# A change to a kernel

A Trainium2 kernel in Tile. Each change is traced through the code before it is run; then its result is given, and at the end why.

## The inputs

From the reference program:

~~~python
D_MODEL = 1024
BATCH = 1
SEQ = 512
DEPTH = 1
MEM_LEN = 256
A_HEADS = 8
A_HEAD_DIM = 64
A_WIDTH = A_HEADS * A_HEAD_DIM
MOBA_BLOCK = 256
MOBA_TOPK = 3
Q_BLOCK = 128
G_HEADS = 4
G_WIDTH = D_MODEL - A_WIDTH
G_HEAD_V = G_WIDTH // G_HEADS
G_KEY_WIDTH = G_WIDTH // 2
G_HEAD_K = G_KEY_WIDTH // G_HEADS
G_GATE_RANK = 16
G_GATE_NORM = 16.0
G_CHUNK = 64
MIX_WIDTH = A_WIDTH + G_WIDTH
IN_SPLITS = (A_WIDTH, A_WIDTH, A_WIDTH, G_KEY_WIDTH, G_KEY_WIDTH, G_WIDTH, G_GATE_RANK, G_WIDTH)
IN_COLS = 3 * A_WIDTH + 2 * G_KEY_WIDTH + G_WIDTH + G_GATE_RANK + G_WIDTH
X_HEADS = 4
X_HEAD_DIM = D_MODEL // X_HEADS
D_FF = 4 * D_MODEL
RP_BUCKETS = 32
RP_MAX_DIST = 128
EPS = 1e-6
kernel_name = "hybrid_moba_gla_xattn_block"
_drawn_inputs = setup_inputs
def setup_inputs(seed: int = 0) -> dict:
    key = jax.random.key(seed)
    ks = jax.random.split(key, 20)
    def nrm(k, shape, scale):
        return jax.random.normal(k, shape, jnp.float32) * scale
    def gain(k, shape):
        return 1.0 + 0.05 * jax.random.normal(k, shape, jnp.float32)
    L = DEPTH
    return {
        "x": nrm(ks[0], (BATCH, SEQ, D_MODEL), 1.0),
        "mem": nrm(ks[1], (BATCH, MEM_LEN, D_MODEL), 1.0),
        "rp_table": nrm(ks[2], (RP_BUCKETS, A_HEADS), 0.5),
        "norm_mix": gain(ks[3], (L, D_MODEL)),
        "w_in": nrm(ks[4], (L, D_MODEL, IN_COLS), D_MODEL ** -0.5),
        "w_gate_up": nrm(ks[5], (L, G_GATE_RANK, G_KEY_WIDTH), G_GATE_RANK ** -0.5),
        "b_gate": nrm(ks[6], (L, G_KEY_WIDTH), 0.1),
        "g_norm": gain(ks[7], (L, G_HEAD_V)),
        "w_out": nrm(ks[8], (L, MIX_WIDTH, D_MODEL), MIX_WIDTH ** -0.5),
        "norm_xattn": gain(ks[9], (L, D_MODEL)),
        "norm_mem": gain(ks[10], (L, D_MODEL)),
        "w_xq": nrm(ks[11], (L, D_MODEL, D_MODEL), D_MODEL ** -0.5),
        "w_xkv": nrm(ks[12], (L, D_MODEL, 2 * D_MODEL), D_MODEL ** -0.5),
        "w_xo": nrm(ks[13], (L, D_MODEL, D_MODEL), D_MODEL ** -0.5),
        "norm_mlp": gain(ks[14], (L, D_MODEL)),
        "w_up": nrm(ks[15], (L, D_MODEL, D_FF), D_MODEL ** -0.5),
        "w_down": nrm(ks[16], (L, D_FF, D_MODEL), D_FF ** -0.5),
        "norm_final": gain(ks[17], (D_MODEL,)),
    }
def setup_inputs(seed=0):
    import zlib
    import numpy as np
    out = dict(_drawn_inputs(seed))
    spreads = {}
    factors = {'b_gate': 2.946, 'norm_xattn': 8.0, 'norm_mem': 7.622, 'norm_mlp': 6.148}
    for name, (base, spread) in spreads.items():
        noise = np.random.default_rng([zlib.crc32(name.encode()), seed]).standard_normal(out[name].shape)
        drawn = base * np.exp(spread * noise) if base else spread * noise
        out[name] = __import__('jax').numpy.asarray(drawn.astype(out[name].dtype))
    for name, factor in factors.items():
        out[name] = (out[name] * factor).astype(out[name].dtype)
    return out
~~~

## The kernel

This version passes the check below. Parts that the changes do not touch are left out, as marked.

~~~python
import math
from contextlib import ExitStack
import concourse.bass as bass
import concourse.tile as tile
from concourse import mybir
from concourse.masks import make_identity
from concourse._compat import with_exitstack
F16 = mybir.dt.float16
F32 = mybir.dt.float32
I32 = mybir.dt.int32
AF = mybir.ActivationFunctionType
ALU = mybir.AluOpType
AX = mybir.AxisListType
P = 128
T = 512
M = 256
KT = 8
EPS = 1e-6
NEG = -1e30
SW = 64.0
SA = 16.0
SP = 4096.0
SH = 1.0 / 16
NDIST = 384
LOOK = 3
LOOK_MLP = 5
LOOK_MEM = 6
UP = (
# ... lines 29 to 35 left out
):
    nc = tc.nc
    PE, ACT, DVE, POOL = nc.tensor, nc.scalar, nc.vector, nc.gpsimd
    PSUM = bass.MemoryType.PSUM
    ctx.enter_context(tc.manual_schedule(engines={mybir.EngineType.PE}))
    ACT.preload_act_table_set("natural_log_exp_and_others")
    pc = ctx.enter_context(tc.tile_pool(name="pc", bufs=1))
    pw = ctx.enter_context(tc.tile_pool(name="pw", bufs=1))
    pa = ctx.enter_context(tc.tile_pool(name="pa", bufs=8))
    pst = ctx.enter_context(tc.tile_pool(name="pst", bufs=2))
    psum = ctx.enter_context(tc.tile_pool(name="psum", bufs=1, space=PSUM))
    pdr = ctx.enter_context(tc.tile_pool(name="pdr", bufs=1, space=bass.MemoryType.DRAM))
    def bank(tag, bufs, name):
        return psum.tile([P, 512], F32, tag=tag, bufs=bufs, name=name)
    def gbank(name):
        return bank("pg", 3, name)
    def sbank(name):
        return bank("ps", 5, name)
    csb = pc.tile([P, 352], F32, name="csb")
    mks = [csb[:, 32 * i:32 * i + 32] for i in range(3)]
    wgu = csb[:, 96:352]
    gsb = pc.tile([P, 48], F32, name="gsb")
    nc.sync.dma_start(gsb, gains)
    ones = pc.tile([P, P], F32, name="ones")
    POOL.memset(ones, 1.0)
    ident = pc.tile([P, P], F32, name="ident")
    make_identity(nc, ident)
    one_c = ones[:, 0:1]
    eps_c = pc.tile([P, 1], F32, name="eps_c")
    POOL.memset(eps_c, EPS)
    gneg = pc.tile([P, 48], F32, name="gneg")
    DVE.tensor_scalar(gneg, gsb, -0.5, None, op0=ALU.mult)
    G_MIX, G_X, G_MEM, G_MLP, G_FIN, G_BG, G_GN = 0, 8, 16, 24, 32, 40, 42
    class Weights:
        def __init__(self):
            self.order = []
            self.done = 0
            self.tiles = {}
        def add(self, key, src, width=1024):
            self.order.append((key, src, width))
        def stage(self, width=1024):
            return pw.tile([P, width], F32, tag="wst", bufs=5, name=f"wst{self.done}")
        def load(self, src, width=1024):
            stg = self.stage(width)
            nc.sync.dma_start(stg, src)
            return stg
        def pieces(self, n):
# ... lines 83 to 85 left out
            wt = pw.tile([P, 2, width], F16, tag="whl", bufs=10, name=f"whl{self.done}")
# ... lines 87 to 95 left out
        def ahead(self, upto):
            while self.done < min(upto, len(self.order)):
                key, src, _ = self.order[self.done]
                if key[0] == "mem":
                    self.done += 1
                    src(self.load)
                    continue
                for _ in self.pieces(1):
                    pass
        def get(self, key, look=LOOK):
            pos = next(i for i, o in enumerate(self.order) if o[0] == key) if key not in self.tiles else self.tiles[key][0]
            self.ahead(pos + 1 + look)
            return self.tiles[key][1]
        def add_unit(self, m, j):
            a = {}
            def plain(r, c):
                def f():
                    a[r, c] = self.load(w_down[4 * (m + 4 * (r - 1)) + j + 2 * (c - 1)])
                    return a[r, c]
                return f
            def s3():
                a[2, 1] = plain(2, 1)()
                DVE.tensor_tensor(a[1, 1], a[1, 1], a[2, 1], op=ALU.subtract)
                return a[1, 1]
            def s1():
                a[2, 2] = plain(2, 2)()
                DVE.tensor_tensor(a[2, 1], a[2, 1], a[2, 2], op=ALU.add)
                return a[2, 1]
            def s2():
                DVE.tensor_tensor(a[1, 1], a[2, 2], a[1, 1], op=ALU.subtract)
                return a[1, 1]
            def s4():
                DVE.tensor_tensor(a[1, 2], a[1, 2], a[1, 1], op=ALU.subtract)
                return a[1, 2]
# ... lines 130 to 134 left out
            def plain():
                a["x"] = self.load(w_up[f])
                return a["x"]
            def s3():
                a["y"] = self.load(w_up[f + 16])
                DVE.tensor_tensor(a["x"][:, x1], a["x"][:, x1], a["y"][:, x1], op=ALU.subtract)
                return a["x"][:, x1]
            def s1():
                DVE.tensor_tensor(a["y"][:, x1], a["y"][:, x1], a["y"][:, x2], op=ALU.add)
                return a["y"]
            def s24():
                DVE.tensor_tensor(a["x"][:, x1], a["y"][:, x2], a["x"][:, x1], op=ALU.subtract)
                DVE.tensor_tensor(a["x"][:, x2], a["x"][:, x2], a["x"][:, x1], op=ALU.subtract)
                return a["x"]
# ... lines 149 to 156 left out
    W = Weights()
# ... lines 158 to 176 left out
    for n in (3, 7, 9, 10, 11):
        W.add(("tt", n), w_tt[n])
    for nm, ap in (("out", w_out), ("xq", w_xq), ("xo", w_xo)):
        for n in range(8):
            W.add((nm, n), ap[n])
    for j in range(2):
        for g in UP[j]:
# ... lines 184 to 188 left out
        for m in range(4):
            W.add_unit(m, j)
    def gemm_steps(ps, key, act, c0=0, c1=T, kts=range(8), start=True, stop=True, base=0, look=LOOK, **kw):
        wt = W.get(key, look).rearrange("p s (k c) -> p s k c", k=8)
        kts = list(kts)
        for i, kt in enumerate(kts):
            a = act[base + kt]
            st, sp = start and i == 0, stop and i == len(kts) - 1
            PE.matmul(ps, wt[:, 0, kt, :], a[:, 0, c0:c1], start=st, stop=False, **kw)
            PE.matmul(ps, wt[:, 0, kt, :], a[:, 1, c0:c1], start=False, stop=False, **kw)
            PE.matmul(ps, wt[:, 1, kt, :], a[:, 0, c0:c1], start=False, stop=sp, **kw)
            yield
    def gemm(*a, **k):
        for _ in gemm_steps(*a, **k):
            pass
    def gemm_tok_steps(ps, keys, act, t0, look=LOOK):
        ws = [W.get(k, look).rearrange("p s (k c) -> p s k c", k=2) for k in keys]
        for kt in range(8):
            w = ws[kt // 2]
            a = act[kt]
            st, sp = kt == 0, kt == 7
            PE.matmul(ps, a[:, 0, t0:t0 + P], w[:, 0, kt % 2, :], start=st, stop=False)
            PE.matmul(ps, a[:, 0, t0:t0 + P], w[:, 1, kt % 2, :], start=False, stop=False)
            PE.matmul(ps, a[:, 1, t0:t0 + P], w[:, 0, kt % 2, :], start=False, stop=sp)
            yield
    class Fill:
        def __init__(self):
            self.q = []
        def add(self, *gens):
            self.q.extend(gens)
        def __call__(self, n):
            while n > 0 and self.q:
                try:
                    next(self.q[0])
                    n -= 1
                except StopIteration:
                    self.q.pop(0)
        def until(self, left):
            while len(self.q) > left:
                self(1)
        def drain(self):
            self(1 << 30)
    fill = Fill()
    def split(dst_h, dst_l, src, scale):
        ACT.activation(dst_h, src, AF.Copy, scale=scale)
        DVE.scalar_tensor_tensor(dst_l, src, scale, dst_h, op0=ALU.mult, op1=ALU.subtract)
    def rstd_neg2(ssq, n, dim, nm, out=None):
        y = pst.tile([P, 512], F32, tag="ny", bufs=1, name=f"y{nm}")[:, :n]
        w = pst.tile([P, 512], F32, tag="nw", bufs=2, name=f"w{nm}")[:, :n]
        ACT.activation(w, ssq, AF.Ln, scale=1.0 / dim)
        ACT.activation(y, w, AF.Exp, scale=-0.5)
        ACT.activation(w, y, AF.Square)
        DVE.scalar_tensor_tensor(w, ssq, 1.0 / dim, w, op0=ALU.mult, op1=ALU.mult)
        o = w if out is None else out
        DVE.scalar_tensor_tensor(o, w, 3.0, y, op0=ALU.subtract, op1=ALU.mult)
        return o
    rstds = {}
    def norm_steps(xs, n, gcol, dst, c0, ssq, nm, inplace=False, keep=None):
        w = rstds[nm] = rstd_neg2(ssq, n, 1024, nm)
        for kt in range(8):
            y = xs[kt] if inplace else keep[kt] if keep else pst.tile([P, 256], F32, tag="yn", bufs=4, name=f"yn{nm}_{kt}")
            DVE.scalar_tensor_tensor(y, xs[kt], gneg[:, gcol + kt:gcol + kt + 1], w, op0=ALU.mult, op1=ALU.mult)
            split(dst[kt][:, 0, c0:c0 + n], dst[kt][:, 1, c0:c0 + n], y, SA)
            yield
    def norm_split(*a, **k):
        for _ in norm_steps(*a, **k):
            pass
    class SumSq:
        def __init__(self, acc, name):
            self.acc, self.n, self.name, self.i = acc, acc.shape[1], name, 0
        def add(self, src, eng=None):
            def square(dst):
                if eng is None:
                    ACT.activation(dst, src, AF.Square)
                else:
                    eng.tensor_tensor(dst, src, src, op=ALU.mult)
            if self.i == 0:
                square(self.acc)
            else:
                sq = pst.tile([P, 512], F32, tag="sq", bufs=2, name=f"sq{self.name}_{self.i}")[:, :self.n]
                square(sq)
                E = POOL if self.name[0] == "f" else DVE
                if self.i == 1:
                    E.tensor_scalar(self.acc, self.acc, 1024 * EPS / P, None, op0=ALU.add)
                E.tensor_tensor(self.acc, self.acc, sq, op=ALU.add)
            self.i += 1
        def total(self, last=None, between=None):
            ps = sbank(f"ssq{self.name}")[:, :self.n]
            PE.matmul(ps, ones, self.acc, start=True, stop=last is None)
            if last is not None:
                if between is not None:
                    between()
                sq = pst.tile([P, 512], F32, tag="sq", bufs=2, name=f"sq{self.name}_l")[:, :self.n]
                DVE.tensor_tensor(sq, last, last, op=ALU.mult)
                PE.matmul(ps, ones, sq, start=False, stop=True)
            return ps
    def sums(name, *parts):
        acc = pst.tile([P, 512], F32, tag="acc", bufs=1, name=f"acc{name}")
        return [SumSq(acc[:, a:b], f"{name}{a}") for a, b in parts]
    HALVES = ((0, T // 2), (T // 2, T))
    sx = ExitStack()
    px = sx.enter_context(tc.tile_pool(name="px", bufs=1, side="right"))
    kx = [px.tile([P, 2, M], F16, name=f"kx{n}") for n in range(8)]
    vx = [px.tile([P, 2, 1024], F16, name=f"vx{n}") for n in range(2)]
    sm = ExitStack()
    pm = sm.enter_context(tc.tile_pool(name="pm", bufs=1, side="right"))
    mixf = [pm.tile([P, T], F32, name=f"mix{n}") for n in range(8)]
    mix = [m.bitcast(F16).rearrange("p (s t) -> p s t", s=2) for m in mixf]
    s1 = ExitStack()
    p1 = s1.enter_context(tc.tile_pool(name="p1", bufs=1))
    SX = 4.0
    IX = -0.5 / (SW * SX)
    act0 = [pa.tile([P, 2, T], F16, tag="act", name=f"act0_{k}") for k in range(8)]
    wx = p1.tile([P, T], F32, name="wx")
    wxt = pc.tile([P, 4], F32, name="wxt")
    gx = pc.tile([P, 8], F32, name="gx")
    DVE.tensor_scalar(gx, gsb[:, G_MIX:G_MIX + 8], SX, None, op0=ALU.mult)
    s2 = ExitStack()
    pg = s2.enter_context(tc.tile_pool(name="pgla", bufs=1, reuse_waits="tile"))
    def tmp(nm):
        return p1.tile([P, T], F32, tag="yx", bufs=3, name=nm)
    warm = tmp("warm").bitcast(F16)[:, :T]
    DVE.memset(warm, 0.0)
    psw = gbank("warm")
    for _ in range(10):
        PE.matmul(psw, warm[:, 0:P], warm, start=True, stop=True)
    gq, gk, vg, va = {}, {}, [None] * 4, [None] * 4
    xf = [p1.tile([P, T], F32, tag="qk" if k < 6 else "va", bufs=6 if k < 6 else 4, name=f"xf{k}") for k in range(8)]
    accs = [pst.tile([P, 512], F32, tag=t, bufs=n, name=f"accx{i}") for i, (t, n) in enumerate((("acc", 1), ("nw", 2)))]
    gps = [(sbank if i < 3 else gbank)(f"g{i}") for i in range(4)]
    for j in range(4):
        for i, _ in enumerate(W.pieces(2)):
            k = 2 * j + i
            nc.sync.dma_start(xf[k], x_t[:, k, :])
            ACT.activation(act0[k][:, 0, :], xf[k], AF.Copy, scale=gx[:, k:k + 1])
            DVE.scalar_tensor_tensor(act0[k][:, 1, :], xf[k], gx[:, k:k + 1], act0[k][:, 0, :], op0=ALU.mult, op1=ALU.subtract)
            acc = accs[k // 4]
            sq = acc if k % 4 == 0 else pst.tile([P, 512], F32, tag="sq", bufs=2, name=f"sqx{k}")
            ACT.activation(sq, xf[k], AF.Square)
            if k == 0:
                POOL.tensor_scalar(acc, acc, 1024 * EPS / P, None, op0=ALU.add)
            elif k % 4:
                DVE.tensor_tensor(acc, acc, sq, op=ALU.add)
    nc.sync.dma_start(csb, consts)
    for j in range(4):
        w = W.tiles["gqk", j][1].rearrange("p s (k n c) -> p s k n c", k=2, n=4)
        for i in range(2):
            x = act0[2 * j + i]
            for n, ps in enumerate(gps):
                for a, b in ((0, 0), (0, 1), (1, 0)):
                    PE.matmul(ps, w[:, a, i, n, :], x[:, b, :], start=(j == 0 and i == 0 and a == 0 and b == 0),
                              stop=(j == 3 and i == 1 and a == 1), skip_group_check=True)
            if (j, i) == (3, 0):
                tot = sbank("ssx")
                for m, acc in enumerate(accs):
                    PE.matmul(tot, ones, acc, start=m == 0, stop=m == 1)
                rstd_neg2(tot, T, 1024, "x", wx)
    W.ahead(7)
    def evict(dst, ps, scale):
        DVE.scalar_tensor_tensor(dst, ps, scale * IX, wx, op0=ALU.mult, op1=ALU.mult)
    for n, ps in enumerate(gps):
        t = (gq, gk)[n % 2][n // 2] = pg.tile([P, T], F32, name=f"gqk{n}")
        evict(t, ps, (0.125, 1.0)[n % 2])
    IS = 1.0 / (SW * SA)
    rmask = tmp("rmask")
    POOL.memset(rmask, 1.0)
    POOL.memset(rmask.rearrange("p (n t) -> p n t", t=P)[:, :, 0:1], 0.0)
    psg = gbank("glr")
    wg = W.get("glr").rearrange("p s (k c) -> p s k c", k=8)
    for i in range(2):
        for a, b in ((0, 0), (0, 1), (1, 0)):
            for j in range(4):
                kt = 2 * j + i
                PE.matmul(psg[32 * j:32 * j + 32, :], wg[:, a, kt, :], act0[kt][:, b, :],
                          start=(i == 0 and a == 0 and b == 0), stop=(i == 1 and a == 1),
                          tile_position=(0, 32 * j), skip_group_check=True)
    glr = pg.tile([P, T], F32, tag="gz", bufs=5, name="glr")
    evict(glr, psg, 1.0)
    def v3(t, s):
        return t.rearrange("p (n t) -> p n t", t=s)
    def vg_steps(t):
        ps = gbank(f"vg{t}")
        yield from gemm_tok_steps(ps, [("vg", j) for j in range(4)], act0, t * P, 5)
        vg[t] = pg.tile([P, 512], F32, name=f"vgs{t}")
        ACT.activation(vg[t], ps, AF.Copy, scale=wxt[:, t:t + 1])
    def va_steps(t):
        ps = gbank(f"va{t}")
        yield from gemm_tok_steps(ps, [("va", j) for j in range(4)], act0, t * P)
        va[t] = p1.tile([P, 2, 512], F16, tag="va", bufs=4, name=f"vas{t}")
        split(va[t][:, 0, :], va[t][:, 1, :], ps, wxt[:, t:t + 1])
    aq, ak = {}, {}
    def qk_steps(p):
        for lst, col, sc in ((aq, 0, 0.125), (ak, 4, 1.0)):
            ps = gbank(f"qk{col + p}")
            yield from gemm_steps(ps, ("tt", col + p), act0)
            nm = f"qks{col + p}"
            lst[p] = p1.tile([P, 2, T], F16, tag="qk", bufs=6, name=nm) if p < 3 else pt.tile([P, 2, T], F16, name=nm)
            y = tmp(f"qkf{col + p}")
            evict(y, ps, SA * sc)
            split(lst[p][:, 0, :], lst[p][:, 1, :], y, 1.0)
    SM = 4.0
    EM = -0.5 * SA / (SW * SM)
    actm = [mix[k // 2][:, k % 2, :].rearrange("p (s t) -> p s t", s=2) for k in range(8)]
    gmem = pc.tile([P, 8], F32, name="gmem")
    DVE.tensor_scalar(gmem, gsb[:, G_MEM:G_MEM + 8], SM, None, op0=ALU.mult)
    wmt = pc.tile([P, 2], F32, name="wmt")
    wm = pg.tile([P, M], F32, name="wm")
    accm = pst.tile([P, 512], F32, tag="acc", bufs=1, name="accm")
    def mem_half(j):
        def f(load):
# ... lines 399 to 403 left out
            for i in range(2):
# ... lines 405 to 408 left out
                else:
                    sq = pst.tile([P, 512], F32, tag="sq", bufs=2, name=f"sqm{j}{i}")
                    ACT.activation(sq, mf, AF.Square)
                    DVE.tensor_tensor(accm, accm, sq, op=ALU.add)
        return f
    mem.extend(mem_half(j) for j in range(2))
    def memsum_steps():
        psm = sbank("ssm")[:, :M]
        PE.matmul(psm, ones, accm[:, :M], start=True, stop=False)
        PE.matmul(psm, ones, accm[:, M:], start=False, stop=True)
        rstd_neg2(psm, M, 1024, "m", wm)
        yield
    def memrow_steps():
        pw_ = sbank("wmt")
        for t in range(2):
            PE.transpose(pw_[:, t * P:t * P + P], wm[:, t * P:t * P + P], ident)
        DVE.tensor_scalar(wmt, pw_.rearrange("p (n t) -> p n t", t=P)[:, :2, 0], EM, None, op0=ALU.mult)
        yield
    def xk_steps(n):
        ps = gbank(f"xk{n}")[:, :M]
        for i, _ in enumerate(gemm_steps(ps, ("xk", n), actm, c1=M, look=LOOK_MEM)):
            if i % 2:
                yield
        kf = pst.tile([P, M], F32, tag="yn", bufs=4, name=f"kf{n}")
        DVE.scalar_tensor_tensor(kf, ps, EM, wm, op0=ALU.mult, op1=ALU.mult)
        split(kx[n][:, 0, :], kx[n][:, 1, :], kf, 1.0)
    def xv_steps(c, t):
        ps = gbank(f"xv{c}{t}")
        yield from gemm_tok_steps(ps, [("xv", 4 * c + j) for j in range(4)], actm, t * P, LOOK_MEM)
        cs = slice(c * 512, c * 512 + 512)
        split(vx[t][:, 0, cs], vx[t][:, 1, cs], ps, wmt[:, t:t + 1])
    def rg_steps(h):
        ps = gbank(f"rg{h}")
        yield from gemm_steps(ps, ("tt", 8 + h), act0)
        x = tmp(f"rgx{h}")
        e, u = (pst.tile([P, 512], F32, tag=t, bufs=2, name=f"rg{t}{h}") for t in ("sq", "nw"))
        evict(x, ps, 1.0)
        ACT.activation(e, x, AF.Exp, scale=-1.0)
        DVE.tensor_scalar(e, e, 1e30, None, op0=ALU.min)
        ACT.activation(u, e, AF.Ln, bias=one_c)
        ACT.activation(u, u, AF.Exp, scale=-1.0)
        DVE.scalar_tensor_tensor(e, e, 1.0, u, op0=ALU.add, op1=ALU.mult)
        DVE.scalar_tensor_tensor(u, e, 2.0, u, op0=ALU.subtract, op1=ALU.mult)
# ... lines 452 to 454 left out
    class Gla:
        def zl(self, nm):
            return pg.tile([P, T], F32, tag="gz", bufs=5, name=f"{nm}_{self.pr}")
        def __init__(self, pr):
            self.pr = pr
            bg = gsb[:, G_BG + pr:G_BG + pr + 1]
            psz = sbank(f"z{pr}")
            PE.matmul(psz, wgu[:, pr * P:pr * P + P], glr, start=True, stop=True)
            g = self.g = pg.tile([P, T], F32, tag="gg", bufs=1, name=f"g{pr}")
            DVE.tensor_scalar(g, psz, bg, 0.0, op0=ALU.add, op1=ALU.min)
            e = pg.tile([P, T], F32, tag="ge", bufs=1, name=f"e{pr}")
# ... lines 466 to 469 left out
            b = self.b = pg.tile([P, T], F32, tag="gb", bufs=2, name=f"b{pr}")
# ... lines 471 to 473 left out
        def dref(self, src, s, ref, nm):
            d = pg.tile([P, T], F32, tag="gd", bufs=2, name=f"{nm}_{self.pr}")
            n = T // s
            DVE.tensor_tensor(v3(d, s), v3(src, s), v3(src, s)[:, :, ref:ref + 1].to_broadcast([P, n, s]), op=ALU.subtract)
            return d
        def prep_fine(self):
            q, k = gq[self.pr], gk[self.pr]
            d = self.dref(self.g, 8, 3, "dF")
            qF, kF = self.zl("qF"), self.zl("kF")
            ACT.activation(qF, d, AF.Exp, scale=1.0 / 16)
            ACT.activation(kF, d, AF.Exp, scale=-1.0 / 16)
            DVE.tensor_tensor(qF, qF, q, op=ALU.mult)
            DVE.tensor_tensor(kF, kF, k, op=ALU.mult)
            return kF, qF
        def prep_level(self, s):
            q, k = gq[self.pr], gk[self.pr]
            d = self.dref(self.b, 2 * s, s - 1, f"d{s}")
            dv, qv, kv = v3(d, 2 * s), v3(q, 2 * s), v3(k, 2 * s)
            if s <= 16:
                qz, kz = self.zl(f"qz{s}"), self.zl(f"kz{s}")
                POOL.memset(v3(qz, 2 * s)[:, :, :s], 0.0)
                POOL.memset(v3(kz, 2 * s)[:, :, s:], 0.0)
            else:
                qz = kz = self.zl(f"z{s}")
            qzv, kzv = v3(qz, 2 * s), v3(kz, 2 * s)
            ACT.activation(qzv[:, :, s:], dv[:, :, s:], AF.Exp, scale=1.0 / 16)
            ACT.activation(kzv[:, :, :s], dv[:, :, :s], AF.Exp, scale=-1.0 / 16)
            DVE.tensor_tensor(qzv[:, :, s:], qzv[:, :, s:], qv[:, :, s:], op=ALU.mult)
            DVE.tensor_tensor(kzv[:, :, :s], kzv[:, :, :s], kv[:, :, :s], op=ALU.mult)
            return kz, qz
        def banks(self):
            self.psl = [sbank(f"psL{self.pr}{hh}") for hh in range(2)]
        def small(self, off, kq):
            kk, qq = kq
            for J in range(4):
                for m in range(4):
                    for hh in range(2):
                        r, c = slice(64 * hh, 64 * hh + 64), J * P + 32 * m
                        PE.matmul(self.psl[hh][32 * m:32 * m + 32, off + J * 32:off + J * 32 + 32], kk[r, c:c + 32],
                                  qq[r, c:c + 32], start=True, stop=True,
                                  tile_position=(64 * hh, 32 * m), skip_group_check=True)
        def mid(self, z):
            for J in range(4):
                for m in range(2):
                    for hh in range(2):
                        r, c, o = slice(64 * hh, 64 * hh + 64), J * P + 64 * m, 384 + J * 32
                        PE.matmul(self.psl[hh][64 * m:64 * m + 32, o:o + 32], z[r, c:c + 32],
                                  z[r, c + 32:c + 64], start=True, stop=True,
                                  tile_position=(64 * hh, 64 * m), skip_group_check=True)
        def large(self, z):
            ps64 = sbank(f"ps64_{self.pr}")
            for J in range(4):
                for hh in range(2):
                    r, c = slice(64 * hh, 64 * hh + 64), J * P
                    PE.matmul(ps64[r, J * 64:J * 64 + 64], z[r, c:c + 64], z[r, c + 64:c + 128],
                              start=True, stop=True, tile_position=(64 * hh, 64 * hh), skip_group_check=True)
            adg = self.adg = pg.tile([P, 8, P], F32, tag="adg", bufs=1, name=f"adg{self.pr}")
            POOL.memset(adg, 0.0)
            ac = pg.tile([P, 8, 32], F32, tag="ac", bufs=1, name=f"ac{self.pr}")
            for hh in range(2):
                a4 = ac[:, 4 * hh:4 * hh + 4, :]
                d4 = adg[:, 4 * hh:4 * hh + 4, :]
                mb = [mk.unsqueeze(1).to_broadcast([P, 4, 32]) for mk in (mks[0], mks[1].bitcast(I32), mks[2].bitcast(I32))]
                p4 = [self.psl[hh][:, o:o + P].rearrange("p (n t) -> p n t", t=32) for o in (0, 128, 256, 384)]
                DVE.tensor_tensor(a4, p4[0], mb[0], op=ALU.mult)
                DVE.copy_predicated(a4, mb[1], p4[1])
                DVE.copy_predicated(a4, mb[2], p4[2])
                for m in range(2):
                    r = slice(64 * m, 64 * m + 32)
                    ACT.copy(d4[r, :, 64 * m + 32:64 * m + 64], p4[3][r, :, :])
                ACT.copy(d4[0:64, :, 64:128], ps64[64 * hh:64 * hh + 64, 0:256].rearrange("p (n t) -> p n t", t=64))
            for m in range(4):
                r = slice(32 * m, 32 * m + 32)
                DVE.tensor_copy(adg[r, :, r], ac[r, :, :])
        def prep_cross(self):
            q, k, b = gq[self.pr], gk[self.pr], self.b
            kc = self.kc = self.zl("kc")
            d = self.dref(b, P, P - 1, "dc")
            ACT.activation(kc[:, :384], d[:, :384], AF.Exp, scale=-1.0 / 16)
            DVE.tensor_tensor(kc[:, :384], kc[:, :384], k[:, :384], op=ALU.mult)
            et = self.et = pg.tile([P, 4], F32, tag="et", bufs=1, name=f"et{self.pr}")
            ACT.activation(et, v3(b, P)[:, :, P - 1], AF.Exp, scale=1.0 / 16)
            qb = self.qb = self.zl("qb")
            ACT.activation(qb[:, :384], b[:, 128:512], AF.Exp, scale=1.0 / 16)
            DVE.tensor_tensor(qb[:, :384], qb[:, :384], q[:, 128:512], op=ALU.mult)
        def keys(self):
            ps = sbank(f"kT{self.pr}")
            for J in range(3):
                PE.transpose(ps[:, J * P:J * P + P], self.kc[:, J * P:J * P + P], ident)
            self.kT = pg.tile([P, 384], F32, tag="kT", bufs=1, name=f"kT{self.pr}")
            ACT.copy(self.kT, ps[:, 0:384])
        def states(self):
            ps = sbank(f"st{self.pr}")
            for J in range(3):
                for hh in range(2):
                    h = 2 * self.pr + hh
                    PE.matmul(ps[64 * hh:64 * hh + 64, J * P:J * P + P], self.kT[:, J * P + 64 * hh:J * P + 64 * hh + 64],
                              vg[J][:, h * P:h * P + P], start=True, stop=True,
                              tile_position=(0, 64 * hh), skip_group_check=True)
            st = self.st = pg.tile([P, 384], F32, tag="st", bufs=1, name=f"st{self.pr}")
            ACT.copy(st[:, 0:P], ps[:, 0:P])
            for J in (1, 2):
                c = slice(J * P, J * P + P)
                DVE.scalar_tensor_tensor(st[:, c], st[:, J * P - P:J * P], self.et[:, J:J + 1], ps[:, c], op0=ALU.mult, op1=ALU.add)
        def outp(self):
            self.po = [sbank(f"go{2 * self.pr + hh}") for hh in range(2)]
            for hh in range(2):
                h = 2 * self.pr + hh
                for J in range(4):
                    PE.matmul(self.po[hh][:, J * P:J * P + P], vg[J][:, h * P:h * P + P], self.adg[:, hh * 4 + J, :],
                              start=J == 0, stop=False, skip_group_check=True)
            for J in range(1, 4):
                for hh in range(2):
                    r = slice(64 * hh, 64 * hh + 64)
                    PE.matmul(self.po[hh][:, J * P:J * P + P], self.st[r, J * P - P:J * P], self.qb[r, J * P - P:J * P],
                              start=False, stop=J == 3, skip_group_check=True)
            self.sq = []
            for hh in range(2):
                sq = pg.tile([P, T], F32, tag="gd", bufs=2, name=f"gsq{2 * self.pr + hh}")
                ACT.activation(sq, self.po[hh], AF.Square)
                self.sq.append(sq)
        def norm(self, hh):
            h = 2 * self.pr + hh
            pv = sbank(f"gss{h}")
            PE.matmul(pv, ones, self.sq[hh], start=True, stop=True)
            v = pg.tile([P, T], F32, tag="gd", bufs=2, name=f"gv{h}")
            ACT.activation(v, pv, AF.Identity, bias=eps_c, scale=1.0 / (P * SA * SA))
            w = rstd_neg2(v, T, 1.0, f"g{h}")
            DVE.scalar_tensor_tensor(mixf[4 + h], self.po[hh], gneg[:, G_GN:G_GN + 1], w, op0=ALU.mult, op1=ALU.mult)
    oh = pst.tile([P, 512], F32, tag="acc", bufs=1, name="oh")[0:33, :NDIST]
    nc.sync.dma_start(oh, onehot)
    rpt = pc.tile([33, 8], F32, name="rpt")
    POOL.memset(rpt, 1.0)
    nc.sync.dma_start(rpt[0:32, :], rp)
    psb = sbank("bv")
    PE.matmul(psb[0:8, 0:NDIST], rpt, oh, start=True, stop=True)
    bvec = pst.tile([P, 512], F32, tag="sq", bufs=2, name="bvec")[0:8, :NDIST]
    DVE.tensor_copy(bvec, psb[0:8, 0:NDIST])
    bscr1 = pdr.tile([8, NDIST], F32, name="bscr1")
    nc.gpsimd.dma_start(bscr1, bvec)
    bscr = pdr.tile([8, P, T], F32, name="bscr")
    nc.gpsimd.dma_start(
        bass.AP(tensor=bscr.tensor, offset=bscr.offset, ap=[[P * T, 8], [T + 1, P], [1, NDIST]]),
        bass.AP(tensor=bscr1.tensor, offset=bscr1.offset, ap=[[NDIST, 8], [0, P], [1, NDIST]]),
    )
    bias = {}
    def load_bias(p):
        bias[p] = []
        for hh in range(2):
            h = 2 * p + hh
            bq = (pt if p % 2 else p1).tile([P, T], F32, tag="bq", bufs=2, name=f"bq{h}")
            nc.sync.dma_start(bq[:, 256:], bscr[h, :, 127:383])
            POOL.tensor_copy(bq[:, :256], bq[:, 256:257].to_broadcast([P, 256]))
            bias[p].append(bq)
    fill.add(*[vg_steps(t) for t in range(4)], qk_steps(0), qk_steps(1), memsum_steps())
    fill.add(xk_steps(0), xk_steps(1), memrow_steps(), *[xk_steps(n) for n in range(2, 8)])
    fill.add(*[xv_steps(c, t) for c in range(2) for t in range(2)])
    fill(7)
    gl = [Gla(0), Gla(1)]
    pw_ = sbank("wxt")
    for t in range(4):
        PE.transpose(pw_[:, t * P:t * P + P], wx[:, t * P:t * P + P], ident)
    DVE.tensor_scalar(wxt, pw_.rearrange("p (n t) -> p n t", t=P)[:, :, 0], SA * IX, None, op0=ALU.mult)
    for pr in range(2):
        if pr == 1:
            load_bias(0)
        G = gl[pr]
        f, z8 = G.prep_fine(), G.prep_level(8)
        fill(24 if pr == 0 else 8)
        G.banks()
        G.small(0, f)
        z16 = G.prep_level(16)
        fill(4)
        G.small(128, z8)
        z32 = G.prep_level(32)
        fill(4)
        G.small(256, z16)
        z64 = G.prep_level(64)
        fill(6)
        G.mid(z32[0])
        G.prep_cross()
        fill(6)
        G.large(z64[0])
        fill(6)
        G.keys()
        fill(6)
        G.states()
        fill(6)
        G.outp()
        fill(6)
        for hh in range(2):
            G.norm(hh)
            fill(4)
        if pr == 0:
            fill.add(rg_steps(0))
    fill.drain()
    s2.close()
    s3 = ExitStack()
    pt = s3.enter_context(tc.tile_pool(name="patt", bufs=1, reuse_waits="tile"))
    class Pair:
        def __init__(self, p):
            self.p, self.pr = p, {}
            self.bq = bias.pop(p)
            self.sm = pt.tile([P, 3, 4, 2], F32, tag="sm4", bufs=2, name=f"sm4_{p}")
        def score(self, qt):
            p = self.p
            n = P * (qt + 1)
            pss = [sbank(f"s{p}_{qt}_{hh}")[:, :n] for hh in range(2)]
            qs = slice(qt * P, qt * P + P)
            for i, (a, b) in enumerate(((0, 0), (0, 1), (1, 0))):
                for hh, ps in enumerate(pss):
                    r = slice(64 * hh, 64 * hh + 64)
                    PE.matmul(ps, aq[p][r, a, qs], ak[p][r, b, :n], start=i == 0, stop=i == 2)
            mx, ng, sm = (self.sm[:, i, qt, :] for i in range(3))
            for hh, ps in enumerate(pss):
                s = self.pr[qt, hh] = pt.tile([P, n], F32, tag=f"p{qt}", bufs=2, name=f"p{p}_{qt}_{hh}")
# ... lines 690 to 700 left out
        def parts(self, qt):
            if qt == 3:
                self.pq = [pt.tile([P, 2, 10, P], F16, tag="pq", bufs=3, name=f"pq{self.p}_{hh}") for hh in range(2)]
# ... lines 704 to 713 left out
        def trans(self):
            self.ph = []
            for hh in range(2):
                pT = pt.tile([P, 20, P], F16, tag="pT", bufs=3, name=f"pT{self.p}_{hh}")
                nc.sync.dma_start(pT, self.pq[hh].rearrange("p s n t -> p (s n t)"), transpose=True)
                self.ph.append(pT.rearrange("p (s n) t -> p s (n t)", s=2))
    def attn_out(pair):
        p = pair.p
        ps = sbank(f"o{p}")
        offs = (0, 512, 1024, 896)
        for kt in range(4):
            n = T - P * kt
            for a, b in ((0, 0), (0, 1), (1, 0)):
                for hh in range(2):
                    h = 2 * p + hh
                    PE.matmul(ps[64 * hh:64 * hh + 64, P * kt:T], va[kt][:, a, 64 * h:64 * h + 64],
                              pair.ph[hh][:, b, offs[kt]:offs[kt] + n],
                              start=(kt == 0 and a == 0 and b == 0), stop=(kt == 3 and a == 1),
                              tile_position=(0, 64 * hh), skip_group_check=True)
        split(mix[p][:, 0, :], mix[p][:, 1, :], ps, 1.0 / SP)
    NPRE = 4
    early = {}
    def early_steps():
        for kts in ((0, 1, 4, 5), (6,), (7,)):
            for n in range(NPRE):
                if n not in early:
                    early[n] = sbank(f"out{n}")
                yield from gemm_steps(early[n], ("out", n), mix, 0, T, kts, start=kts[0] == 0, stop=False, skip_group_check=True)
    def residual_steps(nm, act, hf, ssq):
        c0 = hf * HT
        ns = range(8)
        if nm == "out":
            ns = range(NPRE, 8)
            if hf == 0:
                for n in range(NPRE):
                    yield from gemm_steps(early[n], (nm, n), act, 0, T, (2, 3), start=False, skip_group_check=True)
                    DVE.scalar_tensor_tensor(xr[n], early[n], IS, xr[n], op0=ALU.mult, op1=ALU.add)
                    for i in range(2):
# ... lines 752 to 759 left out
    def load_xr():
        for k in range(8):
            xr[k] = pa.tile([P, T], F32, tag="act", name=f"xr{k}")
            nc.sync.dma_start(xr[k], x_t[:, k, :])
    HT = T // 2
    ssq = sums("out", *HALVES)
    fill.add(qk_steps(2), *[va_steps(t) for t in range(4)], qk_steps(3), *[rg_steps(h) for h in (1, 2, 3)])
    pairs = {}
    for i in range(5):
        if i < 4:
            pairs[i] = Pair(i)
            if i < 3:
                load_bias(i + 1)
        if i in (2, 3):
            fill.until({2: 4, 3: 3}[i])
# ... lines 775 to 796 left out
    pb = ctx.enter_context(tc.tile_pool(name="pb", bufs=8, reuse_waits="tile"))
    def new_act(nm):
        return [pb.tile([P, 2, T], F16, tag="act2", name=f"{nm}{k}") for k in range(8)]
    def normed(nm, hf, ssq, gcol, dst, keep=None):
        c0 = hf * HT
        norm_split([xr[k][:, c0:c0 + HT] for k in range(8)], HT, gcol, dst, c0, ssq, f"{nm}{hf}", keep=keep)
    s4 = ExitStack()
    pq = s4.enter_context(tc.tile_pool(name="pq", bufs=8, reuse_waits="tile"))
# ... lines 805 to 812 left out
    qx = [pq.tile([P, 2, T], F16, tag="qx", name=f"qx{n}") for n in range(8)]
    ox = [pq.tile([P, 2, T], F16, tag="ox", name=f"ox{n}") for n in range(8)]
    def xq_steps(hf):
        c0 = hf * HT
        for n in range(8):
            ps = gbank(f"xq{n}_{hf}")[:, :HT]
            yield from gemm_steps(ps, ("xq", n), act2, c0, c0 + HT)
            split(qx[n][:, 0, c0:c0 + HT], qx[n][:, 1, c0:c0 + HT], ps, 1.0 / (16.0 * SW))
    class XHead:
        def __init__(self, h, hf):
            self.h, self.c0, self.nm = h, hf * HT, f"{h}_{hf}"
        def score(self):
            h, c0, nm = self.h, self.c0, self.nm
            ps = sbank(f"xs{nm}")
            for qt in range(2):
                qs = slice(c0 + qt * P, c0 + qt * P + P)
# ... lines 829 to 834 left out
            sm = pq.tile([P, 6], F32, tag="xsm", bufs=3, name=f"xsm{nm}")
            DVE.tensor_reduce(sm[:, 0:2], ps.rearrange("p (n t) -> p n t", t=M), axis=AX.X, op=ALU.max)
            DVE.tensor_scalar(sm[:, 2:4], sm[:, 0:2], -1.0 / (SA * SA), None, op0=ALU.mult)
            pr = pq.tile([P, 2, M], F32, tag="xp", bufs=3, name=f"xp{nm}")
# ... lines 839 to 843 left out
            xq = pq.tile([P, 2, 2, 2, P], F16, tag="xpq", bufs=2, name=f"xpq{nm}")
# ... lines 845 to 848 left out
            pT = pq.tile([P, 8, P], F16, tag="xpT", bufs=3, name=f"xpT{nm}")
            nc.sync.dma_start(pT, xq.rearrange("p s m q t -> p (s m q t)"), transpose=True)
            self.pT = pT.rearrange("p (s n) t -> p s (n t)", s=2)
        def outp(self):
            h, c0 = self.h, self.c0
            ps = sbank(f"xo{self.nm}")
            for dt in range(2):
                o = ps[:, dt * HT:dt * HT + HT]
                dc = slice((2 * h + dt) * P, (2 * h + dt) * P + P)
                for mt in range(2):
                    ms = slice(mt * HT, mt * HT + HT)
                    PE.matmul(o, vx[mt][:, 0, dc], self.pT[:, 0, ms], start=(mt == 0), stop=False)
                    PE.matmul(o, vx[mt][:, 0, dc], self.pT[:, 1, ms], start=False, stop=False)
                    PE.matmul(o, vx[mt][:, 1, dc], self.pT[:, 0, ms], start=False, stop=(mt == 1))
            for dt in range(2):
                split(ox[2 * h + dt][:, 0, c0:c0 + HT], ox[2 * h + dt][:, 1, c0:c0 + HT],
                      ps[:, dt * HT:dt * HT + HT], 1.0 / SP)
# ... lines 866 to 898 left out
    ph = ctx.enter_context(tc.tile_pool(name="ph", bufs=1, reuse_waits="tile"))
    hs, right = {}, {}
    def up_steps(f, c0, c1, last=True):
# ... lines 902 to 904 left out
        r = ph.tile([P, T], F32, tag="hr", bufs=2, name=f"hr{f}_{c0}")[:, :n]
        if f not in hs:
            hs[f] = ph.tile([P, T], F32, tag="hs", bufs=4, name=f"hs{f}")
# ... lines 908 to 915 left out
    def combine(x, y):
        for o, u, v in ((x[:, :HT], x[:, HT:], x[:, :HT]), (x[:, HT:], y[:, HT:], x[:, HT:]),
                        (y[:, HT:], y[:, HT:], x[:, :HT]), (y[:, :HT], y[:, :HT], y[:, HT:])):
            DVE.tensor_tensor(o, u, v, op=ALU.subtract)
    def quarters(f):
        x, y = hs[f], hs[f + 16]
        b11 = ph.tile([P, 2, HT], F16, tag="b11", bufs=8, name=f"b11_{f}")
        b2, t13, t42 = (ph.tile([P, 2, T], F16, tag=t, bufs=8, name=f"{t}_{f}") for t in ("b2", "t13", "t42"))
        split(b11[:, 0, :], b11[:, 1, :], x[:, :HT], 1.0)
        split(b2[:, 0, :], b2[:, 1, :], y, 1.0)
        combine(x, y)
        split(t13[:, 0, :], t13[:, 1, :], x, 1.0)
        split(t42[:, 0, :], t42[:, 1, :], y, 1.0)
        for p, t in ((1, b11), (2, b2[:, :, :HT]), (3, b2[:, :, HT:]), (5, t13[:, :, :HT]), (7, t13[:, :, HT:]),
                     (4, t42[:, :, :HT]), (6, t42[:, :, HT:])):
            right[p, f] = t
    ynorm = {k: ph.tile([P, T], F32, tag="yu", bufs=10, name=f"ynorm{k}") for k in (0, 4, 1, 5, 2, 6, 3, 7)}
    rup = {}
    def rup_steps():
        for k in range(4):
# ... lines 936 to 942 left out
            t13, t42 = (ph.tile([P, 2, T], F16, tag="yu", bufs=10, name=f"{t}_{k}") for t in ("u13", "u42"))
# ... lines 944 to 949 left out
    IU = IS * SH ** 0.5
    def pair_steps(f, order):
        hs[f], hs[f + 16] = (ph.tile([P, T], F32, tag="hs", bufs=4, name=f"hs{g}") for g in (f, f + 16))
        x, y = hs[f], hs[f + 16]
        c11, c12, c21, c22 = x[:, :HT], x[:, HT:], y[:, :HT], y[:, HT:]
        copy = lambda o, ps: ACT.activation(o, ps, AF.Copy, scale=IU)
        acc = lambda o, ps: DVE.scalar_tensor_tensor(o, ps, IU, o, op0=ALU.mult, op1=ALU.add)
        bank = {}
        where = {1: "a", 6: "a", 7: "a", 4: "a", 2: "b", 5: "c", 3: "c"}
        lefts = {1: ("up12", 0), 2: ("up12", 4), 7: ("up7", 0), 5: ("up54", 0), 4: ("up54", 4), 6: ("up63", 0), 3: ("up63", 4)}
        for p in order:
            k = where[p]
            start = k not in bank
            if start:
                bank[k] = (gbank if k == "b" else sbank)(f"u{k}{f}")[:, :HT]
            ps = bank[k]
            nm, k0 = lefts[p]
# ... lines 967 to 977 left out
            elif p == 2:
                acc(c11, ps)
            elif p == 6:
                copy(c12, ps)
            elif p == 5:
                copy(c22, ps)
            elif p == 7:
                acc(c22, ps)
            elif p == 3:
                acc(c12, ps)
                DVE.scalar_tensor_tensor(x, x, 0.0, x, op0=ALU.max, op1=ALU.mult)
            elif p == 4:
# ... lines 990 to 994 left out
    def merge(a, na, b, nb):
        live = [(a, na), (b, nb)]
        while live:
            for g in list(live):
                for _ in range(g[1]):
                    try:
                        next(g[0])
                    except StopIteration:
                        live.remove(g)
                        break
                    yield
    def chain(*gens):
        for g in gens:
            yield from g
    def up_group(g):
        both = lambda f: chain(up_steps(f, 0, T), up_steps(f + 16, 0, T))
        if len(g) == 1:
            return both(g[0])
        if g[1] is None:
            return pair_steps(g[0], (1, 2, 6, 5, 7, 3, 4))
        return merge(pair_steps(g[0], (1, 2, 5, 6, 3, 7, 4)), 4, both(g[1]), 2)
    ID = 1.0 / (SW * SH)
    parts = ((0, HT), (HT, HT + 128), (HT + 128, T))
    ssf = sums("f", *parts)
    def product(ps, m, j, p, kts, start, c=slice(0, HT)):
        w = W.get(("p", m, j, p), LOOK_MLP).rearrange("p s (k c) -> p s k c", k=8)
        for kt in kts:
            b = right[p, 8 * j + kt]
            st, sp = start and kt == 0, kt == 7
            PE.matmul(ps, w[:, 0, kt, :], b[:, 0, c], start=st, stop=False, skip_group_check=not start)
            PE.matmul(ps, w[:, 0, kt, :], b[:, 1, c], start=False, stop=False, skip_group_check=not start)
            PE.matmul(ps, w[:, 1, kt, :], b[:, 0, c], start=False, stop=sp, skip_group_check=not start)
            yield
    class Unit:
        def __init__(self, m, j):
            self.m, self.j, self.nm = m, j, f"{m}{j}"
            self.banks = {}
        def part(self, c):
            if c not in self.banks:
                self.banks[c] = (gbank if c == "b" else sbank)(f"{c}{self.nm}")[:, :HT]
            return self.banks[c]
        def keep(self, ps, nm):
            v = ph.tile([P, HT], F32, tag="v" + nm, bufs=2, name=f"v{nm}{self.nm}")
            ACT.activation(v, ps, AF.Copy, scale=ID)
            return v
        def finish(self, p):
            x1, x2 = (xr[self.m + 4 * i] for i in range(2))
            c11, c12, c21, c22 = x1[:, :HT], x1[:, HT:], x2[:, :HT], x2[:, HT:]
            add = lambda o, v: DVE.tensor_tensor(o, o, v, op=ALU.add)
            acc = lambda o, ps: DVE.scalar_tensor_tensor(o, ps, ID, o, op0=ALU.mult, op1=ALU.add)
            a, b, c = (self.banks.get(k) for k in "abc")
            if p == 1:
                add(c11, self.keep(a, "1"))
            elif p == 2:
                acc(c11, b)
            elif p == 6:
                add(c12, self.keep(a, "2"))
# ... lines 1052 to 1058 left out
            elif p == 3:
                acc(c12, c)
            elif p == 4:
                acc(c21, a)
        def steps(self, order):
            bank = {1: "a", 6: "a", 7: "a", 4: "a", 2: "b", 5: "c", 3: "c"}
            for p, kts in order:
                ps = self.part(bank[p])
                yield from product(ps, self.m, self.j, p, kts, p in (1, 2, 5))
                if kts[-1] == 7:
                    self.finish(p)
    NF = 2
# ... lines 1071 to 1083 left out
    for j in range(2):
        for m in range(4):
# ... lines 1086 to 1090 left out
            if j == 1:
                for (a, b), sq in zip(parts, ssf):
                    for n in (m, m + 4):
                        sq.add(xr[n][:, a:b])
        if j == 0:
            fill.add(*[up_group(g) for g in UP[1]])
            fill.drain()
    def scaled(i):
        a, b = parts[i]
        n = 512 // (b - a)
        ys = [pb.tile([P, n, b - a], F32, tag="act2", name=f"yf{k}_{i}") for k in range(0, 8, n)]
        for k in (0, 1, 2, 4, 5, 6, 3, 7):
            ACT.activation(ys[k // n][:, k % n, :], xr[k][:, a:b], AF.Copy, scale=gneg[:, G_FIN + k:G_FIN + k + 1])
        return ys
    def finish(i, tot, ys):
        a, b = parts[i]
        w = rstd_neg2(tot, b - a, 1024, f"fin{i}")
        n = 512 // (b - a)
        for k, y in enumerate(ys):
            DVE.tensor_tensor(y, y, w.unsqueeze(1).to_broadcast([P, n, b - a]), op=ALU.mult)
            nc.sync.dma_start(out_t[:, k * n:k * n + n, a:b], y)
            yield
    u, v = Unit(2, 1), Unit(3, 1)
# ... lines 1114 to 1120 left out
    fill.drain()
    for (a, b), sq in zip(parts[1:], ssf[1:]):
        sq.add(xr[6][:, a:b])
    fill.add(v.steps([(7, whole)]), u.steps([(3, range(4, 8))]), v.steps([(4, whole)]))
    fill.until(1)
    for (a, b), sq in zip(parts[1:], ssf[1:]):
# ... lines 1127 to 1132 left out
    for (a, b), sq in zip(parts[1:], ssf[1:]):
# ... lines 1134 to 1139 left out
    def last(o, ps):
        DVE.scalar_tensor_tensor(o, ps, ID, o, op0=ALU.mult, op1=ALU.add)
        return o
# ... lines 1143 to 1156 left out
    def tiles(w):
        k, n = w.shape
        u = w.reshape(k // 1024, 8, 128, n // 128, 128).transpose(3, 0, 2, 1, 4)
        return f(u.reshape(-1, 128, 1024))
    def wides(w):
        k, n = w.shape
        u = w.reshape(4, 2, 128, n // 512, 512).transpose(3, 0, 2, 1, 4)
        return f(u.reshape(-1, 128, 1024))
    def cols(v):
        return v.reshape(-1, 128).T
# ... lines 1167 to 1173 left out
    oh = np.zeros((33, NDIST), np.float32)
# ... lines 1175 to 1183 left out
        oh[bk, m] = SA * SA
# ... lines 1185 to 1207 left out
def kernel(**inputs):
# ... lines 1209 to 1215 left out
    for name, a in laid.items():
        arrays[f"in_{name}"] = a
        args.append(nc.dram_tensor(f"in_{name}", a.shape, mybir.dt.from_np(a.dtype), kind="ExternalInput").ap())
    args.append(nc.dram_tensor("out_t", (128, 8, 512), F32, kind="ExternalOutput").ap())
# ... lines 1220 to 1225 left out
~~~

## The check

Each version is built for the chip and then run in the instruction-level simulator with its race detector on. The run must end, and the outputs must be finite and agree with the reference within bounds. A version can fail by a data race, a semaphore race, a deadlock, NaN or inf, wrong values, a read of memory that it has not written, or a refusal by the build. The simulator fills memory that was never written with NaN and refuses most reads of bytes that still belong to an earlier tile. Tile gives a tile its slot at its first write; tiles of one tag take their slots in the order in which the code first writes them, while other ready work may be reordered; a deadlock over slots is found when the kernel is built. The race detector takes semaphore waits and drains, with what follows from them, as order. Queue order serves between TensorE's matmuls and transposes, except in the row-tile case below; on another engine it does not order a compute instruction's write after an earlier compute instruction's read, whatever the distance. It also counts as data races, when nothing orders them, two engines on one PSUM bank and 32-partition quadrant, reads included; two matmuls from different row tiles of one tiling mode into one bank and quadrant; and two Pool instructions in which different Q7 cores both read or both write the same 16 partitions, the cores being counted from each operand's start partition. A wait on an engine's compute instruction covers its earlier compute instructions. Most reads of SBUF or PSUM bytes last written under another tensor's name are refused, padding included.

## Change 1, to the kernel above

~~~diff
--- before.py
+++ after.py
@@ -600,22 +600,23 @@
             ACT.activation(v, pv, AF.Identity, bias=eps_c, scale=1.0 / (P * SA * SA))
             w = rstd_neg2(v, T, 1.0, f"g{h}")
             DVE.scalar_tensor_tensor(mixf[4 + h], self.po[hh], gneg[:, G_GN:G_GN + 1], w, op0=ALU.mult, op1=ALU.mult)
-    oh = pst.tile([P, 512], F32, tag="acc", bufs=1, name="oh")[0:33, :NDIST]
-    nc.sync.dma_start(oh, onehot)
-    rpt = pc.tile([33, 8], F32, name="rpt")
-    POOL.memset(rpt, 1.0)
-    nc.sync.dma_start(rpt[0:32, :], rp)
-    psb = sbank("bv")
-    PE.matmul(psb[0:8, 0:NDIST], rpt, oh, start=True, stop=True)
-    bvec = pst.tile([P, 512], F32, tag="sq", bufs=2, name="bvec")[0:8, :NDIST]
-    DVE.tensor_copy(bvec, psb[0:8, 0:NDIST])
-    bscr1 = pdr.tile([8, NDIST], F32, name="bscr1")
-    nc.gpsimd.dma_start(bscr1, bvec)
     bscr = pdr.tile([8, P, T], F32, name="bscr")
-    nc.gpsimd.dma_start(
-        bass.AP(tensor=bscr.tensor, offset=bscr.offset, ap=[[P * T, 8], [T + 1, P], [1, NDIST]]),
-        bass.AP(tensor=bscr1.tensor, offset=bscr1.offset, ap=[[NDIST, 8], [0, P], [1, NDIST]]),
-    )
+    def table():
+        oh = pst.tile([P, 512], F32, tag="acc", bufs=1, name="oh")[0:33, :NDIST]
+        nc.sync.dma_start(oh, onehot)
+        rpt = pc.tile([33, 8], F32, name="rpt")
+        POOL.memset(rpt, 1.0)
+        nc.sync.dma_start(rpt[0:32, :], rp)
+        psb = sbank("bv")
+        PE.matmul(psb[0:8, 0:NDIST], rpt, oh, start=True, stop=True)
+        bvec = pst.tile([P, 512], F32, tag="sq", bufs=2, name="bvec")[0:8, :NDIST]
+        DVE.tensor_copy(bvec, psb[0:8, 0:NDIST])
+        bscr1 = pdr.tile([8, NDIST], F32, name="bscr1")
+        nc.gpsimd.dma_start(bscr1, bvec)
+        nc.gpsimd.dma_start(
+            bass.AP(tensor=bscr.tensor, offset=bscr.offset, ap=[[P * T, 8], [T + 1, P], [1, NDIST]]),
+            bass.AP(tensor=bscr1.tensor, offset=bscr1.offset, ap=[[NDIST, 8], [0, P], [1, NDIST]]),
+        )
     bias = {}
     def load_bias(p):
         bias[p] = []
@@ -635,8 +636,6 @@
         PE.transpose(pw_[:, t * P:t * P + P], wx[:, t * P:t * P + P], ident)
     DVE.tensor_scalar(wxt, pw_.rearrange("p (n t) -> p n t", t=P)[:, :, 0], SA * IX, None, op0=ALU.mult)
     for pr in range(2):
-        if pr == 1:
-            load_bias(0)
         G = gl[pr]
         f, z8 = G.prep_fine(), G.prep_level(8)
         fill(24 if pr == 0 else 8)
@@ -654,10 +653,14 @@
         G.prep_cross()
         fill(6)
         G.large(z64[0])
+        if pr == 0:
+            table()
         fill(6)
         G.keys()
         fill(6)
         G.states()
+        if pr == 1:
+            load_bias(0)
         fill(6)
         G.outp()
         fill(6)
~~~

### Trace

1. The diff, in order.
 - Hunk 1: `bscr = pdr.tile(...)` stays in place. The rest of the bias-table build (`oh`, `rpt`, `psb`, `bvec`, `bscr1`, two SBUF/DRAM transfers) goes into `def table()`. It touches pst tags "acc" (bufs=1) and "sq" (bufs=2), PSUM tag "ps" (5), pc and pdr.
 - Hunk 2: `load_bias(0)` leaves the top of the `pr == 1` trip. It touches p1 tag "bq" (2) and reads `bscr`.
 - Hunk 3: `table()` is called after `G.large(z64[0])` when `pr == 0`. `load_bias(0)` is called after `G.states()` when `pr == 1`.
 - No shape, index or explicit semaphore changes; Tile generates the waits.

2. Names and operands. `table` closes over `pst`, `pc`, `pdr`, `sbank`, `onehot`, `rp` and `bscr`, all existing before the call. `onehot` and `rp` were used at the same function level before. `oh`, `rpt`, `psb`, `bvec` and `bscr1` are not named in any printed line outside the function. Operand forms are unchanged: the matmul writes PSUM, DVE copies PSUM to SBUF, and Pool touches only SBUF and the DMA. Legality is therefore settled by identical operands.

3. `bscr` and its readers. The writer is the second Pool DMA in `table()`, in the pr=0 trip; the reader is `nc.sync.dma_start(bq[:, 256:], bscr[h, :, 127:383])` in the pr=1 trip. Is the range written? Row r starts at r*513 and has 384 elements. Reading columns 127 to 382 of row r takes positions r*512+127 to r*512+382. The skewed write of row r covers r*513 to r*513+383, that is columns r to r+383 of row r; with r from 0 to 127 columns 127 to 382 always lie inside. The read follows the write in the trace through the same DRAM tile, so Tile records the dependency. `Pair(0)` does `bias.pop(0)` after `fill.drain()`, after `load_bias(0)`. This part holds.

4. PSUM tag "ps". At the call, the two `psL` banks and `ps64` belong to Gla(0), and `bv` makes a fourth. The readers of the first three are the DVE and ACT lines already traced in `large`. `bv` is read by `DVE.tensor_copy(bvec, ...)`. The following `kT`, `st` and `go` tiles take slots as earlier ones are released by already traced readers. No cycle is visible from this tag alone.

5. Tag "sq", two slots. `bvec` is read by the first Pool DMA inside `table()`. Neighbours are `sqm` tiles, each consumed at once by `DVE.tensor_tensor(accm, accm, sq, ...)`. No tile in this tag has its last reader far off, so the slot turns over.

6. Tag "acc", one slot. Its tiles include `accx0`, `accm`, `oh`, `accout` and `accf`. The tile takes the slot at first write and gives it up after its last accessor. `accx0` is last read by the `ssx` matmul, long before. Question: where does `accm` stand when `oh` is first written? Before the change `oh` was written before `fill(7)`, so it could precede `accm`. Now it comes after many fill steps, so the steps need counting.

7. Steps run before `table()` in pr=0: `fill(7)`, `fill(24)`, `fill(4)`, `fill(4)`, `fill(6)` before `mid`, `fill(6)` before `large`. The sum is 7+24+4+4+6+6 = 51. The queue is `vg_steps(0..3)`, each yielding 8 times (32), `qk_steps(0)` with two gemms of 8 (steps 33 to 48), `qk_steps(1)` (49 to 64), then `memsum_steps` (65). So at `table()` the queue stands three steps into `qk_steps(1)`. The `memsum_steps` body has not run; its two matmuls reading `accm` come 14 steps later in the trace. The `fill(6)` calls after `table()` and after `keys` reach 57 and 63, and the one after `states` runs memsum.

8. Has `accm` been written by step 51? `mem_half` is left out in part and so are the lines that place "mem" in `W.order`, so the exact position is unseen. It can be bounded. `memsum_steps` calls no `W.get`, so both halves must have been loaded by then. The last `W.get` before it is for ("tt", 5), at step 57, which loads through that key's position plus 3. The get for ("tt", 1) at step 49 loads through its own position plus 3. If tt5 follows tt1, a first "mem" entry at tt5+1 or tt5+2 is loaded at step 49. With two "mem" entries both at most tt5+3, the first is at most tt5+2, which is tt1+3. So the first half is loaded at step 49 at the latest, under that key adjacency.

9. A second bound agrees. `vg_steps` uses look 5. If the order starts with four gqk, one glr, four vg, then get of ("vg", 3) at position 8 runs `ahead(14)`, through index 13. With tt0, tt4, tt1, tt5 at 9 to 12, index 13 is the first "mem" entry, loaded already in the first fill step. `accm`'s add lines are in the second half of `mem_half`'s loop body, and the write of `accm` itself is in the omitted branch; it must precede `DVE.tensor_tensor(accm, accm, sq, ...)`. On either bound `accm` is first written before `oh`.

10. Following the slot. `accm` holds the sole "acc" slot. Its last accessors are `PE.matmul(psm, ones, accm[:, :M], ...)` and the one on `accm[:, M:]`, traced at step 65. The first write of `oh`, `nc.sync.dma_start(oh, onehot)`, needs `accm` released, hence those two matmuls complete. `PE.matmul(psb[0:8, 0:NDIST], rpt, oh, ...)` needs that DMA. TensorE is under `tc.manual_schedule(engines={mybir.EngineType.PE})`, so its instructions stay as written, and the `psb` matmul stands before the memsum matmuls. The Trainium skill states that matmuls start and complete in program order. So memsum waits for `psb`, `psb` for `oh`, and `oh` for memsum.

11. Can anything break that cycle? The first writes of one tag keep the code's order, so `oh` cannot move ahead of `accm`. Bufs is 1, and `accx1` is in "nw", so there is no spare slot. The scheduler may reorder other engines but not TensorE. Had `accm` been still unwritten at step 51, `oh` would take the slot first and be freed by `psb`; step 8 makes that unlikely.

12. The moved `load_bias(0)`. Its two `bq` tiles take the two p1 "bq" slots with no earlier holder, and the Pool copy reads column 256 of the DMA'd half. It is harmless and later than the cycle.

13. Weighing. The accesses in steps 3 to 5 and 12 are ordered by Tile. The slot cycle over tag "acc" is the fault met first, since a slot deadlock shows while the kernel is built, before any value is computed. The remaining doubt is the hidden place of the "mem" entries. The forecast is a deadlock.

Verdict before the run: it deadlocks (chance of passing: 6 in 100).

### Result

The version deadlocked.

~~~text
DeadlockException: Deadlock detected!
Tile adg1_1543 (needed by I-1544, InstMemset from kernel.py::531) is waiting for a slot of tag 'adg' of pool 'pgla' (bufs=1); all of that tag's slots are held by adg0_847.
Tile oh_866 (needed by I-867, InstDMACopy from kernel.py::606) is waiting for a slot of tag 'acc' of pool 'pst' (bufs=1); all of that tag's slots are held by accm_404.
Tile xr0_2615 (needed by I-2616, InstDMACopy from kernel.py::766) is waiting for a slot of tag 'act' of pool 'pa' (bufs=8); all of that tag's slots are held by act0_0_116, act0_1_117, act0_2_118, act0_3_119, act0_4_120, act0_5_121, act0_6_122, act0_7_123.
Tile et1_1508 (needed by I-1509, InstActivation from kernel.py::555) is waiting for a slot of tag 'et' of pool 'pgla' (bufs=1); all of that tag's slots are held by et0_793.
Tile whl23_1079 (needed by I-1081, InstActivation from kernel.py::93) is waiting for a slot of tag 'whl' of pool 'pw' (bufs=10); all of that tag's slots are held by whl11_423, whl12_428, whl15_900, whl16_962, whl17_967, whl18_972, whl19_977, whl20_982, whl21_987, whl22_1041.
Tile wst28_1334 (needed by I-1336, InstDMACopy from kernel.py::92) is waiting for a slot of tag 'wst' of pool 'pw' (bufs=5); all of that tag's slots are held by wst23_1078, wst24_1124, wst25_1170, wst26_1222, wst27_1256.
If the tiles on a line above must be live at the same time, raise bufs= for their tag or give some of them another tag.
  line 1223, in kernel: with tile.TileContext(nc) as tc:
~~~

## Trying a fix

Step 10 found this cycle. `oh_866` waits at I-867 (line 606) for tag 'acc' (bufs=1), held by `accm_404`, whose last readers are the memsum matmuls, behind the `psb` matmul in TensorE order. `oh` must leave that tag; 'sq' has same-sized, short-lived tiles.

~~~diff
--- before.py
+++ after.py
@@ -603,5 +603,5 @@
     bscr = pdr.tile([8, P, T], F32, name="bscr")
     def table():
-        oh = pst.tile([P, 512], F32, tag="acc", bufs=1, name="oh")[0:33, :NDIST]
+        oh = pst.tile([P, 512], F32, tag="sq", bufs=2, name="oh")[0:33, :NDIST]
         nc.sync.dma_start(oh, onehot)
         rpt = pc.tile([33, 8], F32, name="rpt")
~~~

`oh` no longer waits for `accm`. Earlier "sq" tiles are released by the `accm` adds, which need no later matmul. The `psb` matmul frees the slot of `oh` and the first Pool DMA that of `bvec`, so later squares can proceed. The tile size and slot count stay the same. The remaining risk is a left-out user of "sq" or a second cycle that this one hid, so passing is likely. Chance of passing: 89 in 100.

The patched version passed the check.

The pass confirms that moving `oh` to "sq" cures the deadlock with both moved blocks kept; the patched version was not run on a chip. The forecast's "released by the `accm` adds" is too narrow: the `sqx` tiles of "sq" are released by adds into `accs`. The try's "must leave that tag" is too strict: by the same argument a second "acc" slot, if SBUF has room for it, would also let `oh` be written while `accm` is live. That was not run.

## Why change 1 failed

The deciding rule, from the check's text, is that tiles of one tag are first written in code order, so a one-slot tag passes on only after its holder's last accessor. `manual_schedule` fixes the TensorE order against it. Before the change `oh` was written ahead of `fill(7)` and of `accm`, and the `psb` matmul freed the slot first.

On a chip. The build stops while the instructions are being ordered, so no program exists and nothing reaches a chip.

The trace in hindsight. The trace's verdict was right. Steps 7 and 10 decided it; 51, 14 and 65 recount correctly. Step 1 is false where it counts "two SBUF/DRAM transfers": `table()` holds four `dma_start` calls, three between SBUF and DRAM and one within DRAM, and nothing later rests on that count. Step 2 is false where it says `oh` is among names "not named in any printed line outside the function": the input layout has `oh = np.zeros((33, NDIST), np.float32)`, another scope, without effect here. Step 5 is incomplete: besides the `sqm` tiles, the `e` tile of `rg_steps` and the later squares of `SumSq` take the tag "sq". This does not touch the verdict.

Steps 8 and 9 rested on left-out lines, step 9 on a guessed order of weights. The message settles that `accm` came first, and its held `whl` names skip 13 and 14. Since `stage` and `pieces` name tiles by `self.done`, that fits "mem" entries at those positions, as step 9 supposed for 13. The trace named no second fault, and the run of the patched version showed none.

To carry over. When a block that writes a tile is moved later, find which other tiles of its tag are now written first and whether they hold all of the tag's slots; where generators are interleaved, count their steps. Then see whether a slot can come free before the moved block has run. Under a hand-fixed TensorE order it cannot if each holder has an accessor on TensorE behind a matmul of the moved block that needs the new tile.
